# A change to a kernel

A Trainium2 kernel in Tile for eight cores. Each change is traced through the code before it is run; then its result is given, and at the end why.

## The inputs

From the reference program:

~~~python
D_MODEL = 1024
BATCH = 1
SEQ = 512
DEPTH = 2
CHUNK = 64
N_MIXERS = 2
N_MLSTM = (DEPTH + 1) // 2
N_RGLRU = DEPTH // 2
ML_HEADS = 8
ML_QK_DIM = D_MODEL // 2 // ML_HEADS
ML_V_DIM = D_MODEL // ML_HEADS
ML_QK = ML_HEADS * ML_QK_DIM
ML_V = ML_HEADS * ML_V_DIM
ML_IN = 2 * ML_QK + 2 * ML_V + 2 * ML_HEADS
GATE_CAP = 15.0
ML_M_INIT = -1e30
LRU_WIDTH = D_MODEL
LRU_BLOCKS = 4
LRU_BLOCK = LRU_WIDTH // LRU_BLOCKS
CONV_WIDTH = 4
LRU_C = 8.0
_FF_RAW = -(-8 * D_MODEL // 3)
D_FF = -(-_FF_RAW // 256) * 256
EPS = 1e-6
kernel_name = "hybrid_mlstm_rglru_trunk"
~~~

The reference program's inputs, by name, type and shape, before any split over the cores:

~~~text
x: bfloat16 [1, 512, 1024]
ml_w_in: bfloat16 [1, 1024, 3088]
ml_b_if: bfloat16 [1, 16]
ml_head_norm: bfloat16 [1, 1024]
ml_w_out: bfloat16 [1, 1024, 1024]
lru_w_in: bfloat16 [1, 1024, 2048]
lru_conv_w: bfloat16 [1, 4, 1024]
lru_conv_b: bfloat16 [1, 1024]
lru_w_gate_a: bfloat16 [1, 4, 256, 256]
lru_b_gate_a: bfloat16 [1, 1024]
lru_w_gate_x: bfloat16 [1, 4, 256, 256]
lru_b_gate_x: bfloat16 [1, 1024]
lru_lambda: bfloat16 [1, 1024]
lru_w_out: bfloat16 [1, 1024, 1024]
norm_pre_mix: bfloat16 [2, 1024]
norm_post_mix: bfloat16 [2, 1024]
norm_pre_ffn: bfloat16 [2, 1024]
norm_post_ffn: bfloat16 [2, 1024]
ffn_w_gate: bfloat16 [2, 1024, 2816]
ffn_w_up: bfloat16 [2, 1024, 2816]
ffn_w_down: bfloat16 [2, 2816, 1024]
~~~

## The kernel

This version passes the check below.

~~~python
import math
from types import SimpleNamespace
import numpy as np
import concourse.bass as bass
from concourse import mybir
BF = mybir.dt.bfloat16
F32 = mybir.dt.float32
I32 = mybir.dt.int32
ALU = mybir.AluOpType
ACTF = mybir.ActivationFunctionType
AX8 = ("core_a", "core_b", "hbm")
G8 = [list(range(8))]
S, D, NB, EPS = 512, 1024, 4, 1e-6
EPS_MAIN = 1.0669231414794922e-05
EPS_REST = EPS * D / 32 - 3 * EPS_MAIN
NCH = 4
T = S // NCH
OT = T // 8
BPC = T // 128
KT = D // 128
DFF = 352
MT = [(0, 128), (128, 128), (256, 96)]
QKVO = 386
def input_shard_spec():
    return {
        "ml_head_norm": (None, AX8),
        "ml_w_out": (None, AX8, None),
        "lru_w_gate_a": (None, ("core_a", "core_b"), None, "hbm"),
        "lru_w_gate_x": (None, ("core_a", "core_b"), None, "hbm"),
        "lru_b_gate_a": (None, AX8),
        "lru_b_gate_x": (None, AX8),
        "lru_lambda": (None, AX8),
        "lru_w_out": (None, AX8, None),
        "ffn_w_gate": (None, None, AX8),
        "ffn_w_up": (None, None, AX8),
        "ffn_w_down": (None, AX8, None),
    }
def kernel(tc, ins, outs):
    nc = tc.nc
    with (
        tc.sbuf_pool(name="const", bufs=1) as cp,
        tc.sbuf_pool(name="work", bufs=2) as wp,
        tc.psum_pool(name="ps", bufs=7) as pp,
        tc.psum_pool(name="warm", bufs=1) as warm,
    ):
        Kernel(tc, nc, ins, outs, cp, wp, pp, warm).run()
class Tile:
    def __init__(self, pool, shape, dt, name, tag, bufs, ready=0.0):
        self.pool, self.shape, self.dt, self.name, self.tag, self.bufs = pool, list(shape), dt, name, tag, bufs
        self.ready, self.real, self.log, self.psum = ready, None, [], tag == "ps"
        self.ids = np.arange(int(np.prod(shape[1:]))).reshape(shape[1:])
    def alloc(self):
        if self.real is None:
            if self.tag == "ps":
                self.real = self.pool.tile(self.shape, self.dt, name="ps", tag="ps")
            else:
                self.real = self.pool.tile(self.shape, self.dt, name=self.name, tag=self.tag, bufs=self.bufs)
        return self.real
    def __getitem__(self, idx):
        rest = idx[1:] if isinstance(idx, tuple) else ()
        mask = np.zeros(self.ids.size, bool)
        mask[np.atleast_1d(self.ids[rest]).ravel()] = True
        return View(self, [("__getitem__", (idx,), {})], mask)
class View:
    def __init__(self, tile, steps, mask):
        self.tile, self.steps, self.mask = tile, steps, mask
    def _more(self, name, *a, **k):
        return View(self.tile, self.steps + [(name, a, k)], self.mask)
    def __getitem__(self, idx):
        return self._more("__getitem__", idx)
    def rearrange(self, *a, **k):
        return self._more("rearrange", *a, **k)
    def unsqueeze(self, *a):
        return self._more("unsqueeze", *a)
    def to_broadcast(self, *a):
        return self._more("to_broadcast", *a)
    def bitcast(self, *a):
        return self._more("bitcast", *a)
    def real(self):
        v = self.tile.alloc()
        for n, a, k in self.steps:
            v = getattr(v, n)(*a, **k)
        return v
    @property
    def n(self):
        return int(self.mask.sum())
class Op:
    def __init__(self, eng, fn, reads, writes, dur, lat, table, key):
        self.eng, self.fn, self.dur, self.lat, self.table, self.key = eng, fn, dur, lat, table, key
        self.reads, self.writes, self.preds, self.succs = reads, writes, [], []
        self.start = self.end = None
LOAD = 1.3
XOW, WQK, WV, WO, MLO = 3.8, 5.5, 6.3, 7.1, 7.9
TANH = {(0, 3), (1, 0)}
COLD = 3.5
RATE = 1750
BIAS = {
    "front": (12.0, 8.0, 4.0, 0.0),
    "ffn0": (12.0, 8.0, 4.0, 0.0),
    "lru": (12.0, 8.0, 4.0, 0.0),
    "ffn1": (12.0, 8.0, 4.0, 0.0),
    "final": (12.0, 8.0, 4.0, 0.0),
}
NLE, EXPT, SQRT, SILU = "natural_log_exp_and_others", "exp_and_others", "sqrt_and_others", "silu_and_others"
class Schedule:
    def __init__(self):
        self.ops, self.key, self.group, self.after = [], ("front", 0), None, None
        self.group_last = {}
    def add(self, eng, fn, reads, writes, dur, lat, table=None, pre=0.0):
        op = Op(eng, fn, reads, writes, dur, lat, table, self.key)
        preds = {}
        for views, is_w in ((reads, False), (writes, True)):
            for v in views:
                for other, mask, w in v.tile.log:
                    bank = v.tile.psum and "PE" in (eng, other.eng)
                    if (w or is_w) and other is not op and (bank or (mask & v.mask).any()):
                        raw = w and not is_w
                        lag = other.lat if raw else (0.0 if other.eng == eng else other.lat)
                        preds[other] = max(preds.get(other, 0.0), lag + pre)
        if eng == "PE" and self.group is not None:
            before = self.group_last.get(self.group)
            if before is not None:
                preds.setdefault(before, 0.0)
            self.group_last[self.group] = op
        if self.after is not None:
            preds.setdefault(self.after, 0.0)
        op.preds = list(preds.items())
        for o, lag in op.preds:
            o.succs.append((op, lag))
        for views, is_w in ((reads, False), (writes, True)):
            for v in views:
                v.tile.log.append((op, v.mask, is_w))
        self.ops.append(op)
        return op
    def order(self):
        for op in reversed(self.ops):
            op.tail = op.dur + max([s.tail + lag for s, lag in op.succs], default=op.lat)
        for op in self.ops:
            op.prio = op.tail + BIAS[op.key[0]][op.key[1]]
            op.left = len(op.preds)
            op.at = max([v.tile.ready for v in op.reads], default=0.0)
            op.tiles = list({id(v.tile): v.tile for v in op.reads + op.writes if v.tile.real is None}.values())
        users, placed = {}, set()
        for op in self.ops:
            for tl in op.tiles:
                users[id(tl)] = users.get(id(tl), 0) + 1
        free_at = {}
        engines = {}
        ready = {}
        done = []
        table = None
        for op in self.ops:
            if op.left == 0:
                ready.setdefault(op.eng, set()).add(op)
            engines[op.eng] = 3.4 if op.eng == "ACT" else 0.0
        count = 0
        while count < len(self.ops):
            best = None
            for eng, cand in ready.items():
                t_eng = engines[eng]
                items = []
                for op in cand:
                    t = max(op.at, t_eng)
                    ok = True
                    for tl in op.tiles:
                        if id(tl) in placed:
                            continue
                        slots = free_at.setdefault((id(tl.pool), tl.tag), [0.0] * tl.bufs)
                        if not slots:
                            ok = False
                            break
                        t = max(t, min(slots))
                    if ok:
                        sw = LOAD if op.table and op.table != table else 0.0
                        items.append((t, sw, op))
                if not items:
                    continue
                t0 = min(max(t, t_eng) + sw * 0.999 for t, sw, _ in items)
                pick = None
                for t, sw, op in items:
                    if t + sw <= t0 + 0.02 or (sw and t <= t0 - 0.5 * LOAD):
                        if pick is None or op.prio > pick[2].prio:
                            pick = (t, sw, op)
                if best is None or pick[0] < best[0]:
                    best = pick + (eng,)
            if best is None:
                raise RuntimeError("no instruction can be placed")
            t, sw, op, eng = best
            if sw:
                t = max(engines[eng] + LOAD, t)
                table = op.table
            op.start, op.end = t, t + op.dur * (1.6 if eng == "PE" and t < COLD else 1.0)
            engines[eng] = op.end
            ready[eng].discard(op)
            for tl in op.tiles:
                slots = free_at[(id(tl.pool), tl.tag)]
                if id(tl) not in placed:
                    placed.add(id(tl))
                    slots.remove(min(slots))
                users[id(tl)] -= 1
                if users[id(tl)] == 0:
                    slots.append(op.end + 0.1)
            for s, lag in op.succs:
                s.left -= 1
                s.at = max(s.at, op.end + lag)
                if s.left == 0:
                    ready.setdefault(s.eng, set()).add(s)
            done.append(op)
            count += 1
        done.sort(key=lambda o: o.start)
        self.end = max(o.end + o.lat for o in done)
        return done
class Engine:
    def __init__(self, sched, name, real):
        self._s, self._name, self._real = sched, name, real
    def __getattr__(self, method):
        def call(*args, **kw):
            table = kw.pop("table", None)
            writes, reads = [], []
            for i, a in enumerate(args):
                if isinstance(a, View):
                    (writes if i == 0 else reads).append(a)
            for k, a in kw.items():
                if isinstance(a, View):
                    (writes if k in ("out", "accum_out") else reads).append(a)
            dur, lat = cost(self._name, method, writes, reads)
            def fn():
                r = lambda a: a.real() if isinstance(a, View) else a
                return getattr(self._real, method)(*[r(a) for a in args], **{k: r(a) for k, a in kw.items()})
            return self._s.add(self._name, fn, reads, writes, dur, lat, table)
        return call
def cost(eng, method, writes, reads):
    n = writes[0].n
    every = reads + writes
    psum = any(v.tile.psum for v in every)
    wide = psum or any(v.tile.dt in (F32, I32) for v in every)
    if eng == "PE":
        if reads[0].tile.dt == F32:
            return max(n * 4.0 / 1950.0, 0.2), 0.2
        return max(n / 1950.0, 0.035), 0.2
    if eng == "DVE":
        per = 1 / 960.0 if wide else 1 / 1920.0
        if "scan" in method:
            per = 2 / 960.0
        if method == "reciprocal":
            per = 8 / 960.0
        return (0.125 if psum else 0.06) + n * per, 0.13
    if eng == "ACT":
        return 0.13 + n / 1190.0, 0.1
    return 0.12 + n / 480.0, 0.1
class Kernel:
    def __init__(self, tc, nc, ins, outs, cp, wp, pp, warm):
        self.tc, self.hw, self.ins, self.out = tc, nc, ins, outs[0]
        self.cp, self.wp, self.pp = cp, wp, pp
        self.sched = Schedule()
        self.warm = warm.tile([128, 512], F32, name="warm")
        self.nc = SimpleNamespace(
            tensor=Engine(self.sched, "PE", nc.tensor),
            vector=Engine(self.sched, "DVE", nc.vector),
            scalar=Engine(self.sched, "ACT", nc.scalar),
            gpsimd=Engine(self.sched, "POOL", nc.gpsimd),
        )
    def ps(self, shape, dt=F32):
        return Tile(self.pp, shape, dt, "ps", "ps", 7)
    def c(self, shape, dt, name):
        return Tile(self.cp, shape, dt, name, name, 1)
    def w(self, shape, dt, name, bufs=2):
        return Tile(self.wp, shape, dt, name, name, bufs)
    def loaded(self, shape, dt, name, ready):
        t = Tile(self.cp, shape, dt, name, name, 1, ready)
        t.alloc()
        return t
    def load(self):
        nc, ins = self.hw, self.ins
        sp, act = nc.sync, nc.scalar
        def get(eng, tile, key, src):
            eng.dma_start(out=tile.real[key], in_=src)
        x = ins["x"]
        w = ins["ml_w_in"][0].rearrange("(k p) n -> p k n", p=128)
        self.xow = {0: self.loaded([OT, D], BF, "xow0", XOW), 1: self.loaded([(NCH - 1) * OT, D], BF, "xow1", XOW + 0.5)}
        self.g0r = self.loaded([9, 128], BF, "g0r", 2.8)
        self.wqk = self.loaded([128, KT, 128], BF, "wqk", WQK)
        self.wv = self.loaded([128, KT, 130], BF, "wv", WV)
        self.wo = self.loaded([128, KT, 128], BF, "wo", WO)
        self.bif = self.loaded([128, 2], BF, "bif", 5.0)
        self.mlo = self.loaded([128, D], BF, "mlo", MLO)
        A = slice(None)
        bi = ins["ml_b_if"]
        get(act, self.g0r, (slice(0, 8), A), ins["norm_pre_mix"][0].rearrange("(k p) -> k p", p=128))
        get(act, self.g0r, (slice(8, 9), A), ins["ml_head_norm"][0:1, :])
        act.preload_act_table_set(NLE)
        pid = sp.partition_id()
        for c in range(NCH):
            to, r = (self.xow[0], 0) if c == 0 else (self.xow[1], c - 1)
            get(sp, to, (slice(r * OT, (r + 1) * OT), A), x[0, bass.ds(sp.snap(pid * OT) + c * T, OT), :])
        apid = act.partition_id()
        h64 = act.snap(apid * 64)
        get(act, self.wqk, (A, A, slice(0, 64)), w[:, :, bass.ds(h64, 64)])
        get(act, self.wqk, (A, A, slice(64, 128)), w[:, :, bass.ds(h64 + 512, 64)])
        h128 = sp.snap(pid * 128)
        get(sp, self.wv, (A, A, slice(128, 129)), w[:, :, bass.ds(pid + 3072, 1)])
        get(sp, self.wv, (A, A, slice(129, 130)), w[:, :, bass.ds(pid + 3080, 1)])
        get(sp, self.bif, (A, slice(0, 1)), bi[0:1, bass.ds(pid, 1)].broadcast_to([128, 1]))
        get(sp, self.bif, (A, slice(1, 2)), bi[0:1, bass.ds(pid + 8, 1)].broadcast_to([128, 1]))
        get(sp, self.wv, (A, A, slice(0, 128)), w[:, :, bass.ds(h128 + 1024, 128)])
        get(sp, self.wo, (A, A, A), w[:, :, bass.ds(h128 + 2048, 128)])
        get(sp, self.mlo, (A, A), ins["ml_w_out"][0])
        vr = self.vrows = self.loaded([128, 128], BF, "vrows", 17.2)
        nc.gpsimd.memset(vr.real[:], 0.0)
        def row(i, n, src):
            get(sp, vr, (slice(i, i + n), A), src)
        names = ["norm_pre_mix", "norm_post_mix", "norm_pre_ffn", "norm_post_ffn"]
        for i, nm in enumerate(names):
            row(16 * i, 16, ins[nm].rearrange("l (k p) -> (l k) p", p=128))
        cw = ins["lru_conv_w"][0]
        sib = sp.snap((pid // 2) * 256 + (128 - (pid % 2) * 128))
        row(64, 4, cw[:, bass.ds(h128, 128)])
        row(68, 4, cw[:, bass.ds(sib, 128)])
        row(72, 1, ins["lru_conv_b"][:, bass.ds(h128, 128)])
        row(73, 1, ins["lru_conv_b"][:, bass.ds(sib, 128)])
        row(74, 1, ins["lru_b_gate_a"][:, :])
        row(75, 1, ins["lru_b_gate_x"][:, :])
        row(76, 1, ins["lru_lambda"][:, :])
        self.fg, self.fu, self.fd = [None] * 2, [None] * 2, [None] * 2
        def load_ffn(l, ready):
            for nm, lst in (("gate", self.fg), ("up", self.fu)):
                t = lst[l] = self.loaded([128, KT, DFF], BF, f"f{nm}{l}", ready + (2.2 if nm == "up" else 0.0))
                get(sp, t, (A, A, A), ins[f"ffn_w_{nm}"][l].rearrange("(k p) n -> p k n", p=128))
            t = self.fd[l] = self.loaded([128, 3, D], BF, f"fd{l}", ready + 4.4)
            for m, (o, n) in enumerate(MT):
                get(sp, t, (slice(0, n), m, A), ins["ffn_w_down"][l, o:o + n, :])
        load_ffn(0, 19.8)
        self.pid, self.h128, self.sib = pid, h128, sib
        self.half = sp.snap((pid % 2) * 128)
        self.other = sp.snap(128 - (pid % 2) * 128)
        self.later_weights()
    def later(self, shape, name):
        return Tile(self.cp, shape, BF, name, name, 1)
    def later_weights(self):
        ins, h128 = self.ins, self.h128
        lw = ins["lru_w_in"][0].rearrange("(k p) n -> p k n", p=128)
        self.lwi = [self.later([128, KT, 128], f"lwi{i}") for i in range(3)]
        self.lg = [self.later([128, 2, 128], f"lg{i}") for i in range(2)]
        self.lwo = self.later([128, D], "lwo")
        p = self.pieces = [
            [(t[:], lw[:, :, bass.ds(o, 128)])] for t, o in zip(self.lwi, (h128 + 1024, self.sib + 1024, h128))
        ]
        small = []
        for t, nm in zip(self.lg, ("lru_w_gate_a", "lru_w_gate_x")):
            small += [(t[:, i, :], ins[nm][0, 0][bass.ds(o, 128), :]) for i, o in enumerate((self.half, self.other))]
        p.append(small)
        p.append([(self.lwo[:], ins["lru_w_out"][0])])
        for lst, nm in ((self.fg, "gate"), (self.fu, "up")):
            t = lst[1] = self.later([128, KT, DFF], f"f{nm}1")
            src = ins[f"ffn_w_{nm}"][1].rearrange("(k p) n -> p k n", p=128)
            p += [[(t[:, k:k + 2, :], src[:, k:k + 2, :])] for k in range(0, KT, 2)]
        t = self.fd[1] = self.later([128, 3, D], "fd1")
        p += [[(t[0:n, m, :], ins["ffn_w_down"][1, o:o + n, :])] for m, (o, n) in enumerate(MT)]
    def trickle(self):
        if not self.pieces:
            return
        gate = self.sched.ops[-1]
        for view, src in self.pieces.pop(0):
            def fn(view=view, src=src):
                dma = self.hw.sync.dma_start(out=view.real(), in_=src)
                self.tc.add_manual_dep(
                    dma.ins, gate.inst.ins.name,
                    mybir.DependencyInfo(mybir.DependencyClass.Sync, mybir.DependencyReason.DATA),
                    reason="weights between the exchanges",
                )
            self.sched.after = gate
            self.sched.add("SP", fn, [], [view], max(view.n * 256 / 180e3, 0.3), 2.0)
            self.sched.after = None
    def consts(self):
        nc = self.nc
        gp, V = nc.gpsimd, nc.vector
        wz = self.c([128, 512], BF, "wz")
        V.memset(wz[:], 0.0)
        ones = self.c([128, 128], F32, "ones")
        V.memset(ones[:], 1.0)
        self.ones = ones
        self.rmean = self.c([128, 128], BF, "rmean")
        V.memset(self.rmean[:], 1.0 / D)
        self.epsr = self.c([128, 3 * OT], BF, "epsr")
        V.memset(self.epsr[0:96, :], EPS_MAIN)
        V.memset(self.epsr[96:128, :], EPS_REST)
        idf = self.c([128, 128], F32, "idf")
        gp.affine_select(out=idf[:], in_=ones[:], pattern=[[-1, 128]], compare_op=ALU.is_equal,
                         fill=0.0, base=0, channel_multiplier=1)
        self.idf = idf
        self.idb = self.c([128, 128], BF, "idb")
        V.tensor_copy(self.idb[:], idf[:])
        self.um = self.c([128, 128], F32, "um")
        gp.memset(self.um[:], 0.0)
        gp.affine_select(out=self.um[:], in_=self.um[:], pattern=[[1, 128]], compare_op=ALU.is_ge,
                         fill=-1.0, base=0, channel_multiplier=-1)
        self.mask = self.c([128, 128], F32, "mask")
        gp.memset(self.mask[:], 0.0)
        gp.affine_select(out=self.mask[:], in_=self.mask[:], pattern=[[1, 128]], compare_op=ALU.is_ge,
                         fill=1e30, base=0, channel_multiplier=-1)
        self.floor = self.c([128, 1], F32, "floor")
        gp.memset(self.floor[:], -1e30)
        self.m15 = self.c([128, 1], F32, "m15")
        gp.memset(self.m15[:], -15.0)
        self.mhalf = self.c([128, 1], F32, "mhalf")
        gp.memset(self.mhalf[:], -0.5)
        self.va = []
        for b in range(NB):
            va = self.c([128, 129], BF, f"va{b}")
            gp.memset(va[:, 128:129], 1.0)
            self.va.append(va)
        self.wz = wz
    def rsqrt(self, x, shp, name):
        V = self.nc.vector
        y0 = self.w(shp, F32, name + "_y", 3)
        V.tensor_scalar(out=y0[:].bitcast(I32), in0=x.bitcast(I32), scalar1=-0.5, scalar2=float(0x5F3759DF),
                        op0=ALU.mult, op1=ALU.add)
        a = self.w(shp, F32, name + "_a", 3)
        V.tensor_tensor(out=a[:], in0=x, in1=y0[:], op=ALU.mult)
        b = self.w(shp, F32, name + "_b", 3)
        V.tensor_tensor(out=b[:], in0=a[:], in1=y0[:], op=ALU.mult)
        q = self.w(shp, F32, name + "_q", 3)
        V.scalar_tensor_tensor(out=q[:], in0=b[:], scalar=-10.0 / 3.0, in1=b[:], op0=ALU.add, op1=ALU.mult)
        r = self.w(shp, F32, name + "_r", 3)
        V.scalar_tensor_tensor(out=r[:], in0=q[:], scalar=5.0, in1=y0[:], op0=ALU.add, op1=ALU.mult)
        return r
    def vectors(self):
        nc = self.nc
        V, A = nc.vector, nc.scalar
        p = self.ps([128, 128], BF)
        nc.tensor.transpose(p[:], self.vrows[:], self.idb[:])
        v = self.v = self.c([128, 128], F32, "vcols")
        V.tensor_copy(v[:], p[:])
        self.hba = self.c([128, 2], F32, "hba")
        V.tensor_scalar(out=self.hba[:], in0=v[:, 74:76], scalar1=0.5, scalar2=None, op0=ALU.mult)
        lam = v[:, 76:77]
        t = self.lamt = self.c([128, 6], F32, "lamt")
        V.scalar_tensor_tensor(out=t[:, 0:1], in0=lam, scalar=-1.0, in1=lam, op0=ALU.mult, op1=ALU.max)
        A.activation(t[:, 1:2], t[:, 0:1], ACTF.Exp, scale=-1.0, table=NLE)
        A.activation(t[:, 2:3], t[:, 1:2], ACTF.Ln, bias=1.0, table=NLE)
        V.tensor_scalar(out=t[:, 3:4], in0=lam, scalar1=0.0, scalar2=None, op0=ALU.min)
        self.ls4 = self.c([128, 3], F32, "ls4")
        V.tensor_tensor(out=t[:, 4:5], in0=t[:, 3:4], in1=t[:, 2:3], op=ALU.subtract)
        for i, s in enumerate((4.0, -4.0, 8.0)):
            V.tensor_scalar(out=self.ls4[:, i:i + 1], in0=t[:, 4:5], scalar1=s, scalar2=None, op0=ALU.mult)
    def conv_diag(self):
        self.cd = self.c([128, 8, 128], BF, "cdiag")
        for i in range(8):
            self.nc.vector.tensor_scalar(out=self.cd[:, i, :], in0=self.idb[:], scalar1=self.v[:, 64 + i:65 + i],
                                         scalar2=None, op0=ALU.mult)
    def gain_bc(self, kind, layer):
        i = 16 * kind + 8 * layer
        return self.v[:, i:i + 8].unsqueeze(2).to_broadcast([128, 8, OT])
    def gain0(self):
        nc = self.nc
        pg = self.ps([128, 10], BF)
        nc.tensor.transpose(pg[:, 0:9], self.g0r[:], self.idb[0:9, 0:9])
        self.g0 = self.c([128, 10], F32, "g0")
        nc.vector.tensor_copy(self.g0[:, 0:9], pg[:, 0:9])
        nc.gpsimd.tensor_scalar(out=self.g0[:, 9:10], in0=self.g0[:, 8:9], scalar1=0.375 * math.sqrt(128.0),
                                scalar2=None, op0=ALU.mult)
    def own_norm(self, lo, n):
        nc = self.nc
        w = n * OT
        p = self.ps([128, KT, w], BF)
        for k in range(KT):
            nc.tensor.transpose(p[:, k, :], self.xow[lo][:, k * 128:(k + 1) * 128], self.idb[0:w, 0:w])
        xo = self.c([128, KT, w], F32, f"xo{lo}")
        nc.vector.tensor_copy(xo[:], p[:])
        sq = self.c([128, KT, w], BF, f"xsq{lo}")
        nc.scalar.activation(sq[:], p[:], ACTF.Square)
        st = self.ps([128, w])
        for k in range(KT):
            nc.tensor.matmul(st[:], self.rmean[:], sq[:, k, :], start=(k == 0), stop=(k == KT - 1))
            if k == 0:
                nc.tensor.matmul(st[:], self.rmean[:], self.epsr[:, 0:w], start=False, stop=False)
        og = self.c([128, KT, w], F32, f"xog{lo}")
        nc.gpsimd.tensor_tensor(out=og[:], in0=xo[:], in1=self.g0[:, 0:8].unsqueeze(2).to_broadcast([128, KT, w]),
                                op=ALU.mult)
        r = self.rsqrt(st[:], [128, w], f"xr{lo}")
        for c in range(lo, lo + n):
            a = slice((c - lo) * OT, (c - lo + 1) * OT)
            self.set_stage("front", c)
            y = self.w([128, KT, OT], BF, f"ny{c}")
            nc.vector.scalar_tensor_tensor(out=y[:], in0=og[:, :, a], scalar=0.375,
                                           in1=r[:, a].unsqueeze(1).to_broadcast([128, KT, OT]),
                                           op0=ALU.mult, op1=ALU.mult)
            self.h[c] = xo[:, :, a]
            self.g[c] = self.gather(c, y[:].rearrange("p k t -> p (k t)"), "g")
    def gates(self, c):
        nc = self.nc
        V, A, PE = nc.vector, nc.scalar, nc.tensor
        sl = slice(c * BPC, (c + 1) * BPC)
        xT = self.w([128, KT, 8, OT], BF, "xT")
        V.tensor_copy(xT[:], self.g[c][:].rearrange("p r (k t) -> p k r t", k=KT))
        p = self.ps([128, 130])
        for k in range(KT):
            PE.matmul(p[:], xT[:, k].rearrange("p r t -> p (r t)"), self.wv[:, k, :],
                      start=(k == 0), stop=(k == KT - 1))
        gz = self.w([128, 2, BPC], F32, "gz")
        V.tensor_tensor(out=gz[:, :, 0], in0=p[:, 128:130], in1=self.bif[:], op=ALU.add)
        A.copy(self.va[c][:, 0:128], p[:, 0:128])
        V.tensor_scalar(out=gz[:], in0=gz[:], scalar1=600.0, scalar2=None, op0=ALU.min)
        e = self.w([128, 2, BPC], F32, "ge")
        A.activation(e[:], gz[:], ACTF.Exp, scale=2.0 / 15.0, table=NLE)
        V.tensor_scalar(out=e[:], in0=e[:], scalar1=1.0, scalar2=None, op0=ALU.add)
        rc = self.w([128, 2, BPC], F32, "grc")
        V.reciprocal(rc[:], e[:])
        ef = self.w([128, BPC], F32, "ef")
        A.activation(ef[:], rc[:, 1, :], ACTF.Exp, scale=30.0, bias=self.m15[:], table=NLE)
        nlf = self.nlf[c] = self.w([128, BPC], F32, "nlf")
        A.activation(nlf[:], ef[:], ACTF.Ln, bias=1.0, table=NLE)
        V.tensor_scalar(out=self.li[:, sl], in0=rc[:, 0, :], scalar1=-30.0, scalar2=15.0, op0=ALU.mult, op1=ALU.add)
        V.tensor_tensor_scan(out=self.cs[:, sl], data0=self.ones[:, 0:BPC], data1=nlf[:],
                             initial=0.0 if c == 0 else self.cs[:, c * BPC - 1:c * BPC],
                             op0=ALU.mult, op1=ALU.add)
    def gate_rows(self, c):
        nc = self.nc
        V, A, PE = nc.vector, nc.scalar, nc.tensor
        nlf = self.nlf[c]
        sl = slice(c * BPC, (c + 1) * BPC)
        gab = self.ps([128, T])
        for j in range(BPC):
            b = c * BPC + j
            r1 = self.w([128, 128], F32, "r1")
            A.activation(r1[:], self.idf[:], ACTF.Identity, scale=self.li[:, b:b + 1], bias=self.cs[:, b:b + 1])
            r2 = self.w([128, 128], F32, "r2")
            V.scalar_tensor_tensor(out=r2[:], in0=self.um[:], scalar=nlf[:, j:j + 1], in1=r1[:],
                                   op0=ALU.mult, op1=ALU.add)
            PE.matmul(gab[:, j * 128:(j + 1) * 128], self.ones[:], r2[:], start=True, stop=True)
        cum = self.ps([128, 2 * BPC])
        PE.matmul(cum[:, 0:BPC], self.um[:], nlf[:], start=True, stop=False)
        PE.matmul(cum[:, 0:BPC], self.ones[:], self.cs[:, sl], start=False, stop=True)
        V.scalar_tensor_tensor(out=self.gcolb[:, sl], in0=cum[:, 0:BPC], scalar=-math.log(8.0), in1=self.li[:, sl],
                               op0=ALU.add, op1=ALU.add)
        mrow = self.mrow
        V.tensor_tensor_scan(out=mrow[:, c * T:(c + 1) * T], data0=gab[:],
                             data1=self.floor[:].to_broadcast([128, T]),
                             initial=-1e30 if c == 0 else mrow[:, c * T - 1:c * T], op0=ALU.max, op1=ALU.max)
        self.cum = cum
    def gate_floor(self, c):
        nc = self.nc
        cum = self.cum
        sl = slice(c * BPC, (c + 1) * BPC)
        for j in range(BPC):
            b = c * BPC + j
            nc.tensor.matmul(cum[:, BPC + j:BPC + j + 1], self.mrow[0:1, b * 128:(b + 1) * 128], self.ones[0:1, 0:1],
                             start=True, stop=True)
        cumS = self.w([128, BPC], F32, "cumS")
        nc.vector.tensor_copy(cumS[:], cum[:, 0:BPC])
        nm = self.w([128, BPC], F32, "nm")
        nc.vector.tensor_tensor(out=nm[:], in0=cumS[:], in1=cum[:, BPC:2 * BPC], op=ALU.subtract)
        nc.scalar.activation(self.enm[:, sl], nm[:], ACTF.Exp, table=NLE)
    def proj(self, b):
        nc = self.nc
        V, A = nc.vector, nc.scalar
        sl = slice(b * 128, (b + 1) * 128)
        p = [self.ps([128, 128]) for _ in range(2)]
        for i, w in enumerate((self.wqk, self.wo)):
            for k in range(KT):
                nc.tensor.matmul(p[i][:], w[:, k, :], self.rhs(self.g[b], k), start=(k == 0), stop=(k == KT - 1))
        V.tensor_copy(self.qkT[:, 0, sl], p[0][0:64, :])
        A.copy(self.qkT[:, 1, sl], p[0][64:128, :])
        V.tensor_scalar(out=self.og[:, b, :], in0=p[1][:], scalar1=-80.0, scalar2=None, op0=ALU.max)
    def out_gate(self, c):
        nc = self.nc
        A = nc.scalar
        og = self.og[:, c * BPC:(c + 1) * BPC, :]
        e = self.w([128, BPC, 128], F32, "oge")
        A.activation(e[:], og, ACTF.Exp, scale=-1.0, table=NLE)
        A.activation(e[:], e[:], ACTF.Ln, bias=1.0, table=NLE)
        A.activation(og, e[:], ACTF.Exp, scale=-1.0, table=NLE)
    def front(self):
        nc = self.nc
        self.nlf = {}
        self.qkT = self.c([64, 2, S], BF, "qkT")
        self.og = self.c([128, NB, 128], F32, "og")
        self.li = self.c([128, NB], F32, "li")
        self.cs = self.c([128, NB], F32, "cs")
        self.gcolb = self.c([128, NB], F32, "gcolb")
        self.enm = self.c([128, NB], F32, "enm")
        self.mrow = self.c([128, S], F32, "mrow")
        self.h = [None] * NCH
        self.gain0()
        self.own_norm(0, 1)
        self.own_norm(1, NCH - 1)
        for c in range(NCH):
            self.set_stage("front", c)
            self.gates(c)
            for b in range(c * BPC, (c + 1) * BPC):
                self.proj(b)
            self.gate_rows(c)
            self.gate_floor(c)
            self.out_gate(c)
            self.attention(c)
            if c == 0:
                self.vectors()
    def attention(self, c):
        nc = self.nc
        V, A = nc.vector, nc.scalar
        blocks = [c * BPC + j for j in range(BPC)]
        t0 = c * T
        pT = {}
        for i in range((c + 1) * BPC):
            j0 = max(0, i - c * BPC)
            n = T - j0 * 128
            lo = t0 + j0 * 128
            ee = self.w([128, T], F32, "ee", 4)
            bias = self.gcolb[:, i:i + 1]
            if i >= c * BPC:
                mm = self.w([128, 128], F32, "mm")
                V.tensor_tensor(out=mm[:], in0=self.mrow[:, lo:lo + 128], in1=self.mask[:], op=ALU.add)
                A.activation(ee[:, 0:128], mm[:], ACTF.Exp, scale=-1.0, bias=bias, table=NLE)
                if n > 128:
                    A.activation(ee[:, 128:n], self.mrow[:, lo + 128:t0 + T], ACTF.Exp, scale=-1.0, bias=bias, table=NLE)
            else:
                A.activation(ee[:, :n], self.mrow[:, lo:t0 + T], ACTF.Exp, scale=-1.0, bias=bias, table=NLE)
            sc = self.ps([128, T])
            nc.tensor.matmul(sc[:, :n], self.qkT[:, 1, i * 128:(i + 1) * 128], self.qkT[:, 0, lo:t0 + T],
                             start=True, stop=True)
            pt = self.w([128, T], BF, "pT", 6)
            V.tensor_tensor(out=pt[:, :n], in0=ee[:, :n], in1=sc[:, :n], op=ALU.mult)
            pT[i] = (pt, j0)
        yT = self.w([128, T], BF, "yT")
        pv = self.ps([128, BPC, 129])
        den = self.w([128, BPC], F32, "den")
        dn = self.w([128, BPC], F32, "dn")
        ssq = self.w([128, BPC], F32, "ssq")
        for j, b in enumerate(blocks):
            for i in range(b + 1):
                pt, j0 = pT[i]
                o = (j - j0) * 128
                nc.tensor.matmul(pv[:, j, :], pt[:, o:o + 128], self.va[i][:], start=(i == 0), stop=(i == b))
        for j in range(BPC):
            jk = self.w([128, 128], F32, "sqj2")
            A.activation(jk[:], pv[:, j, 0:128], ACTF.Square, accum_out=ssq[:, j:j + 1])
        V.tensor_copy(den[:], pv[:, :, 128])
        V.scalar_tensor_tensor(out=dn[:], in0=den[:], scalar=-1.0, in1=den[:], op0=ALU.mult, op1=ALU.max)
        V.tensor_tensor(out=dn[:], in0=dn[:], in1=self.enm[:, c * BPC:(c + 1) * BPC], op=ALU.max)
        V.scalar_tensor_tensor(out=dn[:], in0=dn[:], scalar=EPS * 128.0, in1=dn[:], op0=ALU.mult, op1=ALU.mult)
        ms = self.w([128, BPC], F32, "ms")
        V.tensor_tensor(out=ms[:], in0=ssq[:], in1=dn[:], op=ALU.add)
        fac = self.rsqrt(ms[:], [128, BPC], "rq2")
        pt = self.ps([128, T], BF)
        for j, b in enumerate(blocks):
            y = self.w([128, 128], BF, "y")
            A.activation(y[:], pv[:, j, 0:128], ACTF.Copy, scale=fac[:, j:j + 1])
            nc.tensor.transpose(pt[:, j * 128:(j + 1) * 128], y[:], self.idb[:])
        V.scalar_tensor_tensor(out=yT[:], in0=pt[:], scalar=self.g0[:, 9:10], in1=self.og[:, c, :],
                               op0=ALU.mult, op1=ALU.mult)
        self.project_out(c, [(yT[:], self.mlo[:])])
    def project_out(self, c, terms):
        self.sched.group = ("out", c)
        nc = self.nc
        send = self.w([128, 8, KT, OT], BF, f"send{c}")
        for q, (d0, dn) in enumerate(((0, 2), (2, 2), (4, 2), (6, 1), (7, 1))):
            p = self.ps([128, dn, T])
            for dd in range(dn):
                for n, (rhs, w) in enumerate(terms):
                    nc.tensor.matmul(p[:, dd, :], w[:, (d0 + dd) * 128:(d0 + dd + 1) * 128], rhs,
                                     start=(n == 0), stop=(n == len(terms) - 1))
            dst = send[:, :, d0:d0 + dn, :].rearrange("p s d t -> p d s t")
            src = p[:].rearrange("p d (s t) -> p d s t", s=8)
            if q == 3:
                nc.vector.tensor_copy(dst, src)
            else:
                nc.scalar.copy(dst, src)
        self.sched.group = None
        self.o[c] = self.reduce_scatter(c, send)
    def reduce_scatter(self, c, send):
        o = self.w([128, KT * OT], BF, f"rs{c}")
        sent, ov = send[:], o[:]
        def fn():
            sv, ot = sent.real().rearrange("p s d t -> p (s d t)"), ov.real()
            with self.tc.collective(replica_groups=G8, shared_outs=[ot], shared_ins=[sv], sems=1,
                                    stream=f"rs{c}") as cc:
                inc = cc.remote_dma_broadcast_einops(ot, sv, remote_sem=cc.sems[0],
                                                     reduce="R p (S f) -> S p f", op=ALU.add)
                cc.wait_inc(cc.sems[0], inc, acquire=[ot], acquire_for_writing=[sv])
                return cc.last_trigger
        self.sched.add("CC", fn, [sent], [ov], 2.4, 0.1, pre=0.7)
        return o
    def gather(self, c, src, nm, pattern="R p f -> S p R f", shape=(128, 8, KT * OT), **sizes):
        g = self.w(shape, BF, f"{nm}{c}")
        gv = g[:]
        def fn():
            gt = gv.real()
            with self.tc.collective(replica_groups=G8, shared_outs=[gt], sems=1, stream=f"ag{c}") as cc:
                inc = cc.remote_dma_broadcast_einops(gt, src.real(), remote_sem=cc.sems[0],
                                                     repeat=pattern, sizes=sizes or None)
                cc.wait_inc(cc.sems[0], inc, acquire=[gt])
                return cc.last_trigger
        self.sched.add("CC", fn, [src], [gv], 1.6, 0.1)
        return g
    def mean_sq(self, src):
        nc = self.nc
        sq = self.w([128, KT * OT], BF, "nsq", 3)
        nc.scalar.activation(sq[:], src, ACTF.Square)
        p = self.ps([128, OT])
        for k in range(KT):
            nc.tensor.matmul(p[:], self.rmean[:], sq[:, k * OT:(k + 1) * OT], start=(k == 0), stop=(k == KT - 1))
            if k == 0:
                nc.tensor.matmul(p[:], self.rmean[:], self.epsr[:, 0:OT], start=False, stop=False)
        return p
    def inv_rms(self, p):
        return self.rsqrt(p[:], [128, OT], "nr")[:].unsqueeze(1).to_broadcast([128, KT, OT])
    def add_norm(self, c, o, kind, layer, dtype=F32):
        nc = self.nc
        o3 = o[:].rearrange("p (k t) -> p k t", k=KT)
        p = self.mean_sq(o[:])
        og = self.w([128, KT, OT], F32, "n_og", 3)
        nc.gpsimd.tensor_tensor(out=og[:], in0=o3, in1=self.gain_bc(kind, layer), op=ALU.mult)
        r = self.inv_rms(p)
        t = self.w([128, KT, OT], F32, "n_t", 3)
        nc.vector.scalar_tensor_tensor(out=t[:], in0=og[:], scalar=0.375, in1=r, op0=ALU.mult, op1=ALU.mult)
        hn = self.w([128, KT, OT], dtype, f"h{c}" if dtype == F32 else f"hb{c}")
        nc.vector.tensor_tensor(out=hn[:], in0=t[:], in1=self.h[c], op=ALU.add)
        self.h[c] = hn[:]
    def norm(self, c, post, pre):
        nc = self.nc
        self.add_norm(c, self.o[c], *post)
        h = self.h[c]
        p = self.mean_sq(h.rearrange("p k t -> p (k t)"))
        hg = self.w([128, KT, OT], F32, "n_hg", 3)
        nc.gpsimd.tensor_tensor(out=hg[:], in0=h, in1=self.gain_bc(*pre), op=ALU.mult)
        r = self.inv_rms(p)
        y = self.w([128, KT, OT], BF, f"ny{c}")
        nc.vector.scalar_tensor_tensor(out=y[:], in0=hg[:], scalar=0.375, in1=r, op0=ALU.mult, op1=ALU.mult)
        self.g[c] = self.gather(c, y[:].rearrange("p k t -> p (k t)"), "g")
    def rhs(self, g, k):
        return g[:, :, k * OT:(k + 1) * OT]
    def ffn(self, c, layer):
        self.sched.group = ("in", c)
        nc = self.nc
        V, A = nc.vector, nc.scalar
        g = self.g[c]
        terms = []
        for m, (off, n) in enumerate(MT):
            p = [self.ps([128, T]) for _ in range(2)]
            for i, wt in enumerate((self.fg[layer], self.fu[layer])):
                for k in range(KT):
                    nc.tensor.matmul(p[i][:n, :], wt[:, k, off:off + n], self.rhs(g, k),
                                     start=(k == 0), stop=(k == KT - 1))
            t1 = self.w([128, T], F32, "f_t1", 3)
            silu = (layer, c) not in TANH
            if silu:
                A.activation(t1[:n], p[0][:n, :], ACTF.Silu, table=SILU)
            else:
                A.activation(t1[:n], p[0][:n, :], ACTF.Tanh, scale=0.5, table=EXPT)
                t2 = self.w([128, T], F32, "f_t2", 3)
                V.scalar_tensor_tensor(out=t2[:n], in0=t1[:n], scalar=1.0, in1=p[0][:n, :], op0=ALU.add, op1=ALU.mult)
                t1 = t2
            if layer == 0:
                self.trickle()
            hid = self.w([128, T], BF, f"hid{m}")
            V.scalar_tensor_tensor(out=hid[:n], in0=t1[:n], scalar=1.0 if silu else 0.5, in1=p[1][:n, :], op0=ALU.mult, op1=ALU.mult)
            terms.append((hid[:n, :], self.fd[layer][:n, m, :]))
        self.project_out(c, terms)
    def rglru_setup(self):
        self.upad = []
        for h in range(2):
            self.upad.append([self.c([128, 3 + T], BF, f"up{h}_{c}") for c in range(NCH)])
        for h in range(2):
            self.nc.gpsimd.memset(self.upad[h][0][:, 0:3], 0.0)
        self.hlast = None
    def rglru(self, c):
        self.sched.group = ("in", c)
        nc = self.nc
        V, A = nc.vector, nc.scalar
        g = self.g[c]
        uc = []
        for hf in range(2):
            p = self.ps([128, T])
            for k in range(KT):
                nc.tensor.matmul(p[:], self.lwi[hf][:, k, :], self.rhs(g, k),
                                 start=(k == 0), stop=(k == KT - 1))
            up = self.upad[hf][c]
            A.copy(up[:, 3:3 + T], p[:])
            self.trickle()
            if c + 1 < NCH:
                nc.gpsimd.tensor_copy(self.upad[hf][c + 1][:, 0:3], up[:, T:T + 3])
        pg = self.ps([128, T])
        for k in range(KT):
            nc.tensor.matmul(pg[:], self.lwi[2][:, k, :], self.rhs(g, k), start=(k == 0), stop=(k == KT - 1))
        for hf in range(2):
            pc = self.ps([128, T])
            for j in range(4):
                nc.tensor.matmul(pc[:], self.cd[:, 4 * hf + j, :], self.upad[hf][c][:, j:j + T],
                                 start=(j == 0), stop=(j == 3))
            u = self.w([128, T], BF, f"uc{hf}")
            V.tensor_scalar(out=u[:], in0=pc[:], scalar1=self.v[:, 72 + hf:73 + hf], scalar2=None, op0=ALU.add)
            uc.append(u)
        ths = []
        for i, wt in enumerate(self.lg):
            p = self.ps([128, T])
            for hf in range(2):
                nc.tensor.matmul(p[:], wt[:, hf, :], uc[hf][:], start=(hf == 0), stop=(hf == 1))
            th = self.w([128, T], F32, f"lth{i}")
            A.activation(th[:], p[:], ACTF.Tanh, scale=0.5, bias=self.hba[:, i:i + 1], table=EXPT)
            ths.append(th)
        thr, thi = ths
        t2 = self.w([128, T], F32, "l_t2")
        A.activation(t2[:], thr[:], ACTF.Tanh, scale=self.ls4[:, 1:2], bias=self.ls4[:, 1:2], table=EXPT)
        e2 = self.w([128, T], F32, "l_e2")
        A.activation(e2[:], thr[:], ACTF.Exp, scale=self.ls4[:, 2:3], bias=self.ls4[:, 2:3], table=EXPT)
        m2 = self.w([128, T], F32, "l_m2")
        V.scalar_tensor_tensor(out=m2[:], in0=e2[:], scalar=1.0, in1=t2[:], op0=ALU.add, op1=ALU.mult)
        iu = self.w([128, T], F32, "l_iu")
        V.scalar_tensor_tensor(out=iu[:], in0=thi[:], scalar=1.0, in1=uc[0][:], op0=ALU.add, op1=ALU.mult)
        gt = self.w([128, T], F32, "l_gt")
        A.copy(gt[:], pg[:])
        sq = self.w([128, T], F32, "l_sq")
        A.activation(sq[:], pg[:], ACTF.Square)
        cu = self.w([128, T], F32, "l_cu")
        nc.gpsimd.tensor_scalar(out=cu[:], in0=sq[:], scalar1=0.044715, scalar2=1.0, op0=ALU.mult, op1=ALU.add)
        ar = self.w([128, T], F32, "l_ar")
        nc.gpsimd.tensor_tensor(out=ar[:], in0=cu[:], in1=gt[:], op=ALU.mult)
        a = self.w([128, T], F32, "l_a")
        A.activation(a[:], thr[:], ACTF.Exp, scale=self.ls4[:, 0:1], bias=self.ls4[:, 0:1], table=EXPT)
        tg = self.w([128, T], F32, "l_tg")
        A.activation(tg[:], ar[:], ACTF.Tanh, scale=math.sqrt(2.0 / math.pi), table=EXPT)
        mu = self.w([128, T], F32, "l_mu")
        rq = self.rsqrt(m2[:], [128, T], "lq")
        V.scalar_tensor_tensor(out=mu[:], in0=m2[:], scalar=0.375, in1=rq[:], op0=ALU.mult, op1=ALU.mult)
        gg = self.w([128, T], F32, "l_gg")
        V.scalar_tensor_tensor(out=gg[:], in0=tg[:], scalar=1.0, in1=gt[:], op0=ALU.add, op1=ALU.mult)
        bb = self.w([128, T], F32, "l_b")
        V.tensor_tensor(out=bb[:], in0=mu[:], in1=iu[:], op=ALU.mult)
        hs = self.w([128, T], F32, "l_h")
        V.tensor_tensor_scan(out=hs[:], data0=a[:], data1=bb[:],
                             initial=0.0 if self.hlast is None else self.hlast, op0=ALU.mult, op1=ALU.add)
        self.hlast = hs[:, T - 1:T]
        y = self.w([128, T], BF, "l_y")
        V.scalar_tensor_tensor(out=y[:], in0=hs[:], scalar=0.25, in1=gg[:], op0=ALU.mult, op1=ALU.mult)
        self.project_out(c, [(y[:], self.lwo[:])])
    def final(self, c):
        nc = self.nc
        self.add_norm(c, self.o[c], 3, 1, dtype=BF)
        flat = self.h[c].rearrange("p k t -> p (k t)")
        p = self.ps([128, 128], BF)
        nc.tensor.transpose(p[:], flat, self.idb[:])
        fin = self.w([128, 128], BF, f"fin{c}")
        nc.vector.tensor_copy(fin[:], p[:])
        g = self.gather(c, fin[:], "rows", "R (k t) d -> S (R t) k d", [128, 8, 128], k=8)
        def store():
            dst = self.out[0, c * T:(c + 1) * T, :].rearrange("t (k d) -> t k d", k=8)
            self.hw.sync.dma_start(out=dst, in_=g.real[:])
        self.sched.add("SP", store, [g[:]], [], 0.6, 2.5)
    def run(self):
        E = mybir.EngineType
        self.o, self.g = [None] * NCH, [None] * NCH
        self.load()
        self.consts()
        self.rglru_setup()
        self.front()
        for c in range(NCH):
            self.set_stage("ffn0", c)
            self.norm(c, (1, 0), (2, 0))
            if c == 0:
                self.sched.after = self.sched.ops[-1]
                self.conv_diag()
                self.sched.after = None
            self.ffn(c, 0)
        for c in range(NCH):
            self.set_stage("lru", c)
            self.norm(c, (3, 0), (0, 1))
            self.rglru(c)
        for c in range(NCH):
            self.set_stage("ffn1", c)
            self.norm(c, (1, 1), (2, 1))
            self.ffn(c, 1)
        for c in range(NCH):
            self.set_stage("final", c)
            self.final(c)
        table = None
        pe, queued = 0.5, None
        with self.tc.manual_schedule(engines={E.PE, E.Activation, E.DVE}):
            for op in self.sched.order():
                if op.eng == "PE":
                    if self.wz.real is not None and op.start - pe > 0.3:
                        self.keep_clock(op.start - pe, RATE if pe > 3.4 else 1000)
                    pe = op.end
                if op.table and op.table != table:
                    table = op.table
                    if table != NLE:
                        self.hw.scalar.preload_act_table_set(table)
                op.inst = op.fn()
                if op.eng in ("POOL", "CC"):
                    if queued is not None:
                        self.tc.add_manual_dep(
                            op.inst.ins, queued.ins.name,
                            mybir.DependencyInfo(mybir.DependencyClass.NoSync, mybir.DependencyReason.DATA),
                            reason="order on the Pool queue",
                        )
                    queued = op.inst
    def keep_clock(self, gap, rate):
        z = self.wz.real
        n = int(gap * rate / 512 + 0.5)
        for _ in range(n):
            self.hw.tensor.matmul(self.warm[:], z[:, 0:128], z[:], start=True, stop=True)
    def set_stage(self, stage, c):
        self.sched.key = (stage, c)
~~~

## The check

Each version is built for the chip and then run in the instruction-level simulator with its race detector on. The run must end, and the outputs must be finite and agree with the reference within bounds. A version can fail by a data race, a semaphore race, a deadlock, NaN or inf, wrong values, a read of memory that it has not written, or a refusal by the build. The simulator fills memory that was never written with NaN and refuses most reads of bytes that still belong to an earlier tile. Tile gives a tile its slot at its first write; tiles of one tag take their slots in the order in which the code first writes them, while other ready work may be reordered; a deadlock over slots is found when the kernel is built. The race detector takes semaphore waits and drains, with what follows from them, as order. Queue order serves between TensorE's matmuls and transposes, except in the row-tile case below; on another engine it does not order a compute instruction's write after an earlier compute instruction's read, whatever the distance. It also counts as data races, when nothing orders them, two engines on one PSUM bank and 32-partition quadrant, reads included; two matmuls from different row tiles of one tiling mode into one bank and quadrant; and two Pool instructions in which different Q7 cores both read or both write the same 16 partitions, the cores being counted from each operand's start partition. A wait on an engine's compute instruction covers its earlier compute instructions. Most reads of SBUF or PSUM bytes last written under another tensor's name are refused, padding included.

## Change 1, to the kernel above

~~~diff
--- before.py
+++ after.py
@@ -148,7 +148,7 @@
         engines = {}
         ready = {}
         done = []
-        table = None
+        table = NLE
         for op in self.ops:
             if op.left == 0:
                 ready.setdefault(op.eng, set()).add(op)
@@ -290,19 +290,19 @@
         get(act, self.g0r, (slice(8, 9), A), ins["ml_head_norm"][0:1, :])
         act.preload_act_table_set(NLE)
         pid = sp.partition_id()
-        for c in range(NCH):
-            to, r = (self.xow[0], 0) if c == 0 else (self.xow[1], c - 1)
-            get(sp, to, (slice(r * OT, (r + 1) * OT), A), x[0, bass.ds(sp.snap(pid * OT) + c * T, OT), :])
+        get(sp, self.xow[0], (A, A), x[0, bass.ds(sp.snap(pid * OT), OT), :])
+        get(sp, self.wv, (A, A, slice(128, 129)), w[:, :, bass.ds(pid + 3072, 1)])
+        get(sp, self.wv, (A, A, slice(129, 130)), w[:, :, bass.ds(pid + 3080, 1)])
+        h128 = sp.snap(pid * 128)
+        get(sp, self.wv, (A, A, slice(0, 128)), w[:, :, bass.ds(h128 + 1024, 128)])
+        for c in range(1, NCH):
+            get(sp, self.xow[1], (slice((c - 1) * OT, c * OT), A), x[0, bass.ds(sp.snap(pid * OT) + c * T, OT), :])
         apid = act.partition_id()
         h64 = act.snap(apid * 64)
         get(act, self.wqk, (A, A, slice(0, 64)), w[:, :, bass.ds(h64, 64)])
         get(act, self.wqk, (A, A, slice(64, 128)), w[:, :, bass.ds(h64 + 512, 64)])
-        h128 = sp.snap(pid * 128)
-        get(sp, self.wv, (A, A, slice(128, 129)), w[:, :, bass.ds(pid + 3072, 1)])
-        get(sp, self.wv, (A, A, slice(129, 130)), w[:, :, bass.ds(pid + 3080, 1)])
         get(sp, self.bif, (A, slice(0, 1)), bi[0:1, bass.ds(pid, 1)].broadcast_to([128, 1]))
         get(sp, self.bif, (A, slice(1, 2)), bi[0:1, bass.ds(pid + 8, 1)].broadcast_to([128, 1]))
-        get(sp, self.wv, (A, A, slice(0, 128)), w[:, :, bass.ds(h128 + 1024, 128)])
         get(sp, self.wo, (A, A, A), w[:, :, bass.ds(h128 + 2048, 128)])
         get(sp, self.mlo, (A, A), ins["ml_w_out"][0])
         vr = self.vrows = self.loaded([128, 128], BF, "vrows", 17.2)
~~~

### Trace

1. Hunks in order.
 - `order()`: `table = None` becomes `table = NLE`; the list scheduler's opening ScalarE table, a host variable.
 - `load()`: the four-trip x loop is split. `xow[0]` is filled by one `(A, A)` DMA; the `wv` gate columns 128 and 129, `h128`, and `wv` columns 0:128 follow; then `xow[1]` is filled for c = 1..3.
 - The old `h128` line and the three old `wv` lines are deleted. Tiles touched: `xow0`, `xow1`, `wv`. No pool tag, shape or PSUM tile changes.

2. Is `xow[0]` still fully written from the right rows? OT = 512/4/8 = 16 and the tile is `[OT, D]` = [16, 1024]. Before, c = 0 gave rows 0:16 from `pid*16 + 0`. Now `(A, A)` covers the same 16 rows and the source is `bass.ds(sp.snap(pid * OT), OT)`. For core 7 that is x rows 112..127. The shapes are equal.

3. `xow[1]` is [48, 1024]. Trip c = 1: destination 0:16, source pid*16 + 128. Trip c = 2: 16:32, source +256. Trip c = 3: 32:48, source +384; core 7 ends at 112 + 384 + 16 = 512 = S. The old index was r = c - 1 with `r * OT:(r + 1) * OT`, which is the same set. No row stays NaN.

4. Is `wv` complete, and are its names defined before use? The tile is [128, 8, 130]. The writes cover columns 128, 129 and 0:128, disjoint and together 130. `pid` is assigned on the line before the first x load, and `w` at the head of `load()`. `h128 = sp.snap(pid * 128)` comes before its first use at `h128 + 1024`. Its later users (`wo`, `row(64, 4, ...)`, `row(72, 1, ...)`, `self.h128`) still follow. Core 7's largest start is 896 + 1024, ending at 2048; gate columns reach 3080 + 7 = 3087, within ML_IN = 2*512 + 2*1024 + 16 = 3088.

5. Can the new issue order let a consumer read early? The readers are the transposes of `self.xow[lo]` in `own_norm` and the matmul with `self.wv[:, k, :]` in `gates`. No manual semaphore or queue-order assumption guards them: `loaded` allocates the tile, `dma_start` writes its real view, and the consumer's `r(a)` passes a view of that same tile, so Tile derives the wait. The Trainium skill's DMA page says neither queue nor engine orders DMAs, only the completion semaphore; nothing here relied on queue order. The floats XOW and WV only feed `op.at`, an estimate. If `xow1` lands later than 4.3, engines wait longer.

6. Could that lateness close a cycle? The moved DMAs write const tiles with one buffer each, first written at load time, and depend on no compute. They always finish, so static engine order waits on them but never in a circle.

7. Now `table = NLE`. With None, the first NLE op paid `sw = LOAD`; now `sw` is 0 and its start may fall about 1.3 earlier, so later picks and the sorted order may change. Is every produced order legal? An op enters `ready` only when `s.left == 0`, and `t = max(op.at, t_eng)` puts it after every predecessor's end. Durations are positive, so the sort by start keeps predecessors ahead.

8. Slots under a new order: a tile takes `min(slots)`, and a slot returns only as `slots.append(op.end + 0.1)` after the last user. So when an eighth `ps` tile is first written, all users of some earlier one precede it in emission. The middle and last tiles follow the same rule. That leaves slot deadlock no opening in this change.

9. Does the emitted table stay right? `run()` keeps its own `table = None`. The first table op that is NLE sets `table` without a preload, and `act.preload_act_table_set(NLE)` already stands in `load()`. A SILU or EXPT op still reaches `preload_act_table_set(table)`. The scheduler's assumption therefore matches the code better than None did. The `engines[op.eng] = 3.4` start still models that first load.

10. PSUM and clock fillers under a shifted order: `bank` in `add` keeps PE accesses to a tile serial, so `start` precedes the epsilon matmul and later k. ScalarE and VectorE readers of one tile, such as `p` in `gates`, are ordered by Tile's bank tracking. `keep_clock` runs only if `self.wz.real is not None`, after the memset was emitted, and writes only `warm`.

11. Pool and CC instructions stay chained by `queued`, and all eight cores share one program, so collective order agrees across cores. `trickle`'s `gate.inst` exists, since `sched.after` makes the gate a predecessor.

12. Weighing: no fault found. The riskiest access is the `wv` matmul in `gates` against its reordered loads, closed by the three disjoint writes to the same `loaded` tile under Tile's tracking. The residual risk is an unforeseen effect of the reshuffled order. Forecast: the version should pass.

Verdict before the run: it passes the check (chance of passing: 93 in 100).

### Result

The version passed the check.

## Why change 1 passed

A near version read memory that it had not written, or went out of bounds:

~~~text
concourse.bass_interp.WorkerFailure: Worker process crashed during simulation: 1 (exit code 1), 2 (exit code 1), 4 (exit code 1), 6 (exit code 1), 7 (exit code 1), 8 (exit code 1)
Worker 1 raised ValueError: xow1_108: access pattern [[16384, 3], [1, 16384]] at element offset 0, with 2-byte elements, spans bytes [0, 32768) of each partition, counted from the tensor's first byte there, but the tensor's bytes there are [0, 2048). On trn2 a run past the end does not wrap into the next partition: it lands on whatever is allocated after the tensor in the same one. Keep the access inside the tensor, or allocate one tensor that covers the whole range
[cut]
~~~

From that version to this one:

~~~diff
--- before.py
+++ after.py
@@ -149,5 +149,5 @@
         ready = {}
         done = []
-        table = None
+        table = NLE
         for op in self.ops:
             if op.left == 0:
@@ -291,5 +291,4 @@
         act.preload_act_table_set(NLE)
         pid = sp.partition_id()
-        own = x[0].rearrange("(c r t) d -> r c t d", c=NCH, r=8)
         get(sp, self.xow[0], (A, A), x[0, bass.ds(sp.snap(pid * OT), OT), :])
         get(sp, self.wv, (A, A, slice(128, 129)), w[:, :, bass.ds(pid + 3072, 1)])
@@ -297,5 +296,6 @@
         h128 = sp.snap(pid * 128)
         get(sp, self.wv, (A, A, slice(0, 128)), w[:, :, bass.ds(h128 + 1024, 128)])
-        sp.dma_start(out=self.xow[1].real[:].rearrange("(c t) d -> c t d", t=OT), in_=own[bass.ds(pid, 1), 1:NCH][0])
+        for c in range(1, NCH):
+            get(sp, self.xow[1], (slice((c - 1) * OT, c * OT), A), x[0, bass.ds(sp.snap(pid * OT) + c * T, OT), :])
         apid = act.partition_id()
         h64 = act.snap(apid * 64)
~~~

The place where the load could most easily have broken is the fill of `xow[1]`, [48, 1024] in bf16. The passing line writes one slice per trip, `(slice((c - 1) * OT, c * OT), A)`: 0:16, 16:32, 32:48. Each destination pattern starts at its own partition and steps one row of 1024 elements in dim 0, so it stays inside the tensor.

The near version did it in one DMA with `.rearrange("(c t) d -> c t d", t=OT)`. This splits the partition dim. Dim 0 then steps 16 * 1024 = 16384 elements with count 3, and the later dims merge to `[1, 16384]`. The message prints exactly that, `[[16384, 3], [1, 16384]]`, and gives a span of 32768 bytes against the tensor's 2048. The message says that a run past the end does not wrap into the next partition. The Trainium skill's DMA page gives the rule behind it: an SBUF-side pattern takes its partition from dim 0 only, and later steps run inside that partition's row. By that page the bytes would land in unrelated SBUF on a chip; not run there.

The moved `wv` loads write disjoint columns of one tile, and Tile derives the readers' waits. `table = NLE` alters the list scheduler's estimate and the order sorted from it, which still places an op after its predecessors.

The trace in hindsight. Step 3 decided it: the three destination ranges and sources, ending at 112 + 384 + 16 = 512, recount correctly and show every row of `xow1` written inside its bounds. It did not state the dim 0 rule that rules out the near version's split view, though its slices satisfy it. Step 4's column count, 1 + 1 + 128 = 130, and its limit of 3088 also recount. The build and the simulator found no fault in the reshuffled schedule of steps 7 and 8, and the doubt in step 12 about an unforeseen effect of the new order was not borne out; behaviour on a chip is not run.

To carry over. When DMAs that fill one SBUF tile are split or merged, write out the destination's access pattern and check that the dims after dim 0 stay inside one partition's row. Splitting the partition dim in a rearranged SBUF view puts later steps inside one partition's row.
